# A change to a kernel

A Trainium2 kernel in raw Bass. Each change is traced through the code before it is run; then its result is given, and at the end why.

## The inputs

From the reference program:

~~~python
D_MODEL = 1024
BATCH = 1
SEQ = 128
DEPTH = 2
DEC_BATCH = 1
DEC_SEQ = 1024
PAST_LEN = 128
GRID_W = 64
EPS = 1e-6
N_BRANCH = 3
FN_WIDTH = D_MODEL // 4
FN_GROUPS = 4
POOL_WINDOWS = (2, 4, 8, 16)
POOL_WIDTH = D_MODEL // 4
POOL_GC = POOL_WIDTH // len(POOL_WINDOWS)
N_HEADS = 8
QK_NOPE = D_MODEL // 16
QK_ROPE = D_MODEL // 32
V_DIM = D_MODEL // 16
Q_RANK = D_MODEL // 4
KV_RANK = D_MODEL // 8
ATT_WIDTH = N_HEADS * V_DIM
ROPE_THETA = 10000.0
Q_BLOCK = 128
IN_SIZES = (FN_WIDTH, FN_WIDTH, POOL_WIDTH, POOL_WIDTH, Q_RANK, KV_RANK, QK_ROPE, ATT_WIDTH, N_BRANCH * D_MODEL)
IN_WIDTH = sum(IN_SIZES)
kernel_name = "hybrid_fourier_pool_mla_diffusion_step"
_drawn_inputs = setup_inputs
def setup_inputs(seed: int = 0) -> dict:
    key = jax.random.key(seed)
    ks = jax.random.split(key, 24)
    f32 = jnp.float32
    def nrm(k, shape, s):
        return jax.random.normal(k, shape, f32) * s
    return {
        'x_prompt': nrm(ks[0], (BATCH, SEQ, D_MODEL), 1.0),
        'x_sample': nrm(ks[1], (DEC_BATCH, DEC_SEQ, D_MODEL), 1.0),
        'cache_ckv': nrm(ks[2], (DEC_BATCH, DEPTH, PAST_LEN, KV_RANK), 1.0),
        'cache_krope': nrm(ks[3], (DEC_BATCH, DEPTH, PAST_LEN, QK_ROPE), 1.0),
        'c': nrm(ks[4], (DEC_BATCH, D_MODEL), 1.0),
        'c_ctx': nrm(ks[5], (D_MODEL,), 1.0),
        'norm_g': 1.0 + nrm(ks[6], (DEPTH, D_MODEL), 0.02),
        'w_mod': nrm(ks[7], (DEPTH, D_MODEL, 3 * D_MODEL), 0.5 * D_MODEL ** -0.5),
        'b_mod': nrm(ks[8], (DEPTH, 3 * D_MODEL), 0.01),
        'w_in': nrm(ks[9], (DEPTH, D_MODEL, IN_WIDTH), D_MODEL ** -0.5),
        'pool_w': nrm(ks[10], (DEPTH, len(POOL_WINDOWS), POOL_GC, POOL_GC), POOL_GC ** -0.5),
        'pool_scale': 1.0 + nrm(ks[11], (DEPTH, POOL_WIDTH), 0.02),
        'q_norm_g': 1.0 + nrm(ks[12], (DEPTH, Q_RANK), 0.02),
        'w_q_up': nrm(ks[13], (DEPTH, Q_RANK, N_HEADS * (QK_NOPE + QK_ROPE)), Q_RANK ** -0.5),
        'kv_norm_g': 1.0 + nrm(ks[14], (DEPTH, KV_RANK), 0.02),
        'w_kv_up': nrm(ks[15], (DEPTH, KV_RANK, N_HEADS * (QK_NOPE + V_DIM)), KV_RANK ** -0.5),
        'w_br_a': nrm(ks[16], (DEPTH, FN_WIDTH, D_MODEL), FN_WIDTH ** -0.5),
        'w_br_b': nrm(ks[17], (DEPTH, POOL_WIDTH, D_MODEL), POOL_WIDTH ** -0.5),
        'w_br_c': nrm(ks[18], (DEPTH, ATT_WIDTH, D_MODEL), ATT_WIDTH ** -0.5),
        'w_out': nrm(ks[19], (DEPTH, D_MODEL, D_MODEL), D_MODEL ** -0.5),
        'final_norm_g': 1.0 + nrm(ks[20], (D_MODEL,), 0.02),
    }
def setup_inputs(seed=0):
    import zlib
    import numpy as np
    out = dict(_drawn_inputs(seed))
    spreads = {}
    factors = {'cache_ckv': 8.0,
     'cache_krope': 8.0,
     'norm_g': 2.944,
     'b_mod': 3.979,
     'pool_scale': 8.0,
     'q_norm_g': 8.0,
     'w_q_up': 2.746,
     'kv_norm_g': 2.918,
     'final_norm_g': 2.947}
    for name, (base, spread) in spreads.items():
        noise = np.random.default_rng([zlib.crc32(name.encode()), seed]).standard_normal(out[name].shape)
        drawn = base * np.exp(spread * noise) if base else spread * noise
        out[name] = __import__('jax').numpy.asarray(drawn.astype(out[name].dtype))
    for name, factor in factors.items():
        out[name] = (out[name] * factor).astype(out[name].dtype)
    return out
~~~

## The kernel

This version passes the check below. Parts that the changes do not touch are left out, as marked.

~~~python
import numpy as np
from concourse import mybir
from concourse.alu_op_type import AluOpType as ALU
F32 = mybir.dt.float32
F32R = mybir.dt.float32r
ACT = mybir.ActivationFunctionType
AX = mybir.AxisListType
P = 128
D = 1024
DEPTH = 2
SEQ = 128
LAT = 1024
PAST = 128
TOK = LAT + SEQ
TT = TOK // P
KF = D // P
CH = 384
NCH = TOK // CH
CT = CH // P
HEADS = 8
NOPE, ROPE, VDIM = 64, 32, 64
QR, KVR = 256, 128
KEYS = LAT + PAST + SEQ
# ... lines 24 to 27 left out
COL_AIN, COL_AZ, COL_BIN, COL_BZ, COL_Q, COL_KV, COL_CZ, COL_G = 0, 256, 512, 768, 1024, 1280, 1440, 1952
# ... lines 29 to 35 left out
def make_tables():
# ... lines 37 to 57 left out
    chan = np.zeros((P, 3, P))
# ... lines 59 to 117 left out
    for key, first, banks, count in phases:
# ... lines 119 to 122 left out
GATE_ROWS = 17
BRANCH_TILES = ((0, 2), (2, 4), (4, 8))
LATER = [(0, m) for m in range(16, 24)] + [(l, m) for l in range(1, DEPTH) for m in range(24)]
# ... lines 126 to 132 stand in the diff
TILES = HEADS * TT
GROUPS = 5
K_CHUNKS = ((0, 512), (512, 1024), (1024, 1280))
# ... lines 136 to 139 left out
    return h * (3 * TT - 2) + 3 * j + c
STEPS = TILES + 3
PE_STEP = (("turn", 0), ("score", 0), ("mix", 0), ("turn", 1), ("score", 1), ("mix", 1),
# ... lines 143 to 148 stand in the diff
    h, j = divmod(s, TT)
    if j in (3, 5, 7) and h < HEADS:
        slots[1], slots[2] = (h, (j - 3) // 2, (0, 1)), (h, (j - 3) // 2, (2, 3, 4))
    if j in (4, 6, 8) and h < HEADS:
# ... lines 153 to 188 left out
def hybrid_step(nc, x_prompt, x_sample, cache_ckv, cache_krope, c, c_ctx, norm_g, w_mod, b_mod, w_in,
# ... lines 190 to 196 left out
        def put(self, name, shape, dt=F32):
            t = nc.alloc_sbuf_tensor_at(name, [P] + shape, dt, offset=self.at)
            self.at += (4 * int(np.prod(shape)) + 31) // 32 * 32
            assert self.at <= self.end, name
            return t
    SZ_BR, SZ_RAW, SZ_XY, SZ_R2, SZ_WS, SZ_S = 36864, 16384, 73728, 36864, 16384, 17408
    at = base
# ... lines 204 to 207 left out
    def region(name):
        return Region(*starts[name])
# ... lines 210 to 221 left out
    const.at = r.end
# ... lines 223 to 257 left out
    raw = region("raw").put("raw", [4, KF, P])
    r = region("xy")
    XH = r.put("xn_high", [KF, TOK], F32R)
    XL = r.put("xn_low", [KF, TOK], F32R)
    r = region("xy")
    qhatT = r.put("qhatT", [2, TOK])
# ... lines 264 to 277 left out
    kvk = r.put("kvk", [KS, KVW])
    binp = r.put("pool_in", [2, POOLW])
# ... lines 280 to 289 stand in the diff
    r = region("s")
    wq_raw = r.put("wq_raw", [2, HEADS * (NOPE + ROPE)])
    wkv = r.put("wkv", [HEADS * P])
    ckvT = r.put("ckvT", [KEYS])
    wq = r.put("wq_head", [2, 2, P])
# ... lines 295 to 309 left out
    PS = nc.alloc_psum_tensor("ps", [P, 8, 512], F32)
    sems = {}
    def S(name):
        if name not in sems:
            sems[name] = nc.alloc_semaphore(name)
        return sems[name]
    bank_full = [S(f"bank_full{b}") for b in range(8)]
    bank_free = [S(f"bank_free{b}") for b in range(8)]
    raw_in = [S(f"raw_in{s}") for s in range(4)]
    SMALL = 16 * 13
    attn = attention_items()
    def item(l, phase, n):
        first, banks, start = plan[(l, phase)]
        return first + n % banks, start[n % banks] + n // banks
    def pe_takes(pe, l, phase, n):
        b, use = item(l, phase, n)
        if use:
            pe.wait_ge(bank_free[b], use)
        return b
    def filled(eng, l, phase, n):
        b, use = item(l, phase, n)
        eng.wait_ge(bank_full[b], use + 1)
        return b
    def read_out(eng, l, phase, n):
        b, use = item(l, phase, n)
        eng.wait_ge(bank_free[b], use + 1)
    units = []
    unit_at = {}
    def unit(key, srcs, split, release):
# ... lines 339 to 344 stand in the diff
        nonlocal n_split
        unit(key, srcs, n_split, None)
        split_plan.append((unit_at[key], dest, last_in.get(dest)))
        last_in[dest] = release
        n_split += 1
    def wcols(w, l, c0, width=P):
        return w[l].rearrange("(k p) n -> p k n", p=P)[:, :, c0:c0 + width]
    for m in range(16):
        unit(("mod", 0, m), [(0, KF, wcols(w_mod, 0, m * P))], None, (0, "mod", m))
    for l in range(DEPTH):
        for u, (c0, width) in enumerate(TOK_UNITS):
            split_unit(("tok", l, u), [(0, KF, wcols(w_in, l, c0, width))], 2 + u if u < 2 else 4 + u,
                       (l, "tok", (TT if u < 2 else 2 * TT) - 1))
        last_in[0] = (l, "tok", 2 * TT - 1)
# ... lines 359 to 366 stand in the diff
        for u in range(8):
            split_unit(("out", l, u), [(0, KF, wcols(w_out, l, u * P))], (0, 1, 2, 3, 4, 5, 0, 1)[u],
# ... lines 369 to 373 left out
    for n, (srcs, _, _) in enumerate(units):
        arrivals[n % 4] += 16 * len(srcs)
        arrived_at.append(arrivals[n % 4])
    def split_dest(d):
        if d >= 6:
# ... lines 379 to 384 stand in the diff
    def turned_place(m, gg, part):
        h, j = divmod(m, TT)
        if j == 8:
            return PTp[:, part:part + 1, :]
# ... lines 389 to 396 left out
    def load_units(sp, lo, hi):
        for n in range(lo, hi):
            srcs = units[n][0]
            if n >= 4:
                _, k, release = units[n - 4]
                if k is not None:
                    sp.wait_ge(S("split_low"), k + 1)
                elif len(release) == 1:
                    sp.wait_ge(S("mod_sum"), release[0])
                else:
                    filled(sp, *release)
            for k0, k1, src in srcs:
                sp.dma_start(raw_unit(n)[:, k0:k1, :], src).then_inc(raw_in[n % 4], 16)
# ... lines 410 to 430 left out
    def _(sp):
# ... lines 432 to 453 left out
        for l in range(DEPTH):
            for ch in range(NCH):
                low_done(sp, KF * ((l * NCH) + ch + 1))
                sl = slice(ch * CH, (ch + 1) * CH)
                sp.dma_start(park_hi[:, :, sl], XH[:, :, sl].bitcast(F32)).then_inc(S("parked"), 16)
                sp.dma_start(park_lo[:, :, sl], XL[:, :, sl].bitcast(F32)).then_inc(S("parked"), 16)
# ... lines 460 to 465 left out
            sp.dma_start(wkv[:], w_kv_up[l]).then_inc(S("small_in"), 16)
# ... lines 467 to 480 left out
            sp.dma_start(new_krope[0, l], kvk[:, 9, KVR:KVR + ROPE]).then_inc(S("stored"), 16)
            sp.wait_ge(S("parked"), 16 * 6 * (l + 1))
# ... lines 483 to 490 stand in the diff
                sl = slice(0, TOK) if ch is None else slice(ch * CH, (ch + 1) * CH)
# ... lines 492 to 498 stand in the diff
            back(XL, park_lo, 4, 6, "xn_back")
# ... lines 500 to 506 stand in the diff
                    load_branch(sp, l, u - 1)
                load_units(sp, at_unit, unit_at[("gate", l, u)] + 1)
                at_unit = max(at_unit, unit_at[("gate", l, u)] + 1)
# ... lines 510 to 519 left out
            if l + 1 == DEPTH:
                sp.dma_start(finalB[:], final_norm_g.rearrange("(a d) -> a d", a=1).broadcast_to([P, D])).then_inc(S("final_in"), 16)
# ... lines 522 to 535 left out
    def _(act):
        a = nc.scalar
        def split_high(key):
            k = split_k[key]
            n, dest, free_after = split_plan[k]
            arrived(act, n)
            if free_after:
                filled(act, *free_after)
            a.activation(split_dest(dest)[:, 0], raw_unit(n), ACT.Copy).then_inc(S("split_high"), 1)
        def squares(l, ch, out=xhat):
# ... lines 546 to 562 left out
        def norm_values(l, ch, f0, f1):
            for f in range(f0, f1):
# ... lines 565 to 571 left out
                for i, (cond, c0, c1) in enumerate(parts):
                    ins = a.activation(vtmp[:, n % 3, c0:c1], PS[:, b, c0:c1], ACT.Identity,
                                       bias=modT[:, l % 2, f, cond:cond + 1], scale=scaleT[:, f, cond:cond + 1])
                    if i == len(parts) - 1:
                        ins.then_inc(bank_free[b], 1)
# ... lines 577 to 585 left out
        for l in range(DEPTH):
# ... lines 587 to 615 left out
            for u in range(10):
# ... lines 617 to 621 left out
                for ch in range(NCH):
# ... lines 623 to 634 left out
                    ins.then_inc(bank_free[b], 1)
            act.wait_ge(S("parked"), 16 * 6 * (l + 1))
            for n in range(6):
                b = filled(act, l, "turn", 4 + n)
                kt, ch = n // 3, n % 3
                a.activation(qhatT[:, kt, ch * CH:(ch + 1) * CH], PS[:, b, 0:CH], ACT.Copy).then_inc(bank_free[b], 1)
            for s in range(KS):
                b = filled(act, l, "val", s)
                a.activation(V[:, s, :], PS[:, b, :], ACT.Copy).then_inc(bank_free[b], 1)
            for n in range(12):
                b = filled(act, l, "seq", n)
                a.activation(XR[:, n % 2, :, n // 2, :], PS[:, b, 0:256].rearrange("p (c m) -> p c m", c=2),
                             ACT.Copy).then_inc(bank_free[b], 1)
            def exps(m, c):
                if c == 0:
                    act.wait_ge(S("negmax"), l * TILES + m + 1)
# ... lines 651 to 655 left out
                a.activation((P0, P1)[m % 2][:, c * CH:c * CH + w], PS[:, b, 0:w], ACT.Exp,
                             bias=negmax[:, m % 2:m % 2 + 1], accum_out=partsum[:, m % 2, c:c + 1])\
                    .then_inc(bank_free[b], 1)
            def turned_high(m, gg):
# ... lines 660 to 671 left out
                if gg == n - 1:
                    if j < 8 and j % 2 == 0 and h * 4 + j // 2 >= 2:
                        hh, gr = divmod(h * 4 + j // 2 - 2, 4)
                        act.wait_ge(S("gated"), (l * HEADS + hh) * GROUPS + gr + 1)
                    if j == 8 and h:
                        act.wait_ge(S("gated"), (l * HEADS + h) * GROUPS)
                    ins = a.activation(sums_place(m), PS[:, b, CH:CH + P], ACT.Copy)
                ins.then_inc(S("pt_high"), 1)
            def lift(hh, gr):
# ... lines 681 to 683 left out
                if l * HEADS * GROUPS + G:
                    act.wait_ge(S("gated"), l * HEADS * GROUPS + G)
# ... lines 686 to 688 left out
            def beside_high(kind, h, i):
                if kind == "q":
                    sl = slice(i * CH, (i + 1) * CH)
                    read_out(act, l, "attn", attn[(kind, h, i)])
                    if h >= 2 and i == 0:
                        filled(act, l, "score", (h - 1) * (3 * TT - 2) - 1)
                    a.activation(qT[:, h % 2, 0, sl], qtmp[:, i % 2, :], ACT.Copy).then_inc(S("q_high"), 1)
                elif kind == "k":
                    b = filled(act, l, "attn", attn[(kind, h, i)])
                    c0, c1 = K_CHUNKS[i]
                    a.activation(kT[0:NOPE, h % 2, 0, c0:c1], PS[0:NOPE, b, 0:c1 - c0], ACT.Copy)\
                        .then_inc(S("k_high"), 1)
            def values_high(pair, part):
                k0, k1 = VALUE_PARTS[part]
                if pair:
                    filled(act, l, "mixed", 2 * pair * GROUPS - 2 + part)
                else:
                    for n in (KS - 2, KS - 1):
# ... lines 707 to 717 stand in the diff
                for c in range(3):
                    if turned(s - 1, c) is not None:
                        turned_high(s - 1, turned(s - 1, c))
                    if s < TILES and c < parts(s):
                        exps(s, c)
                    if c == 0 and s:
                        for it in beside(s - 1):
                            if it[0] == "q":
                                beside_high(*it)
                for it in beside(s):
                    if it[0] == "k":
# ... lines 729 to 734 stand in the diff
            def branch_weights_high(u):
                k0, k1 = BRANCH_TILES[u // KF]
# ... lines 737 to 746 stand in the diff
                sl = slice(ch * CH, (ch + 1) * CH)
                if ch == 0 and j == 0:
# ... lines 749 to 751 left out
                a.activation(XH[:, j, sl], Y[:, j, sl], ACT.Copy).then_inc(S("y_high"), 1)
            for n in range(24):
                if n == KF:
# ... lines 755 to 757 left out
                    act.wait_ge(S("gated"), HEADS * GROUPS * (l + 1))
# ... lines 759 to 767 left out
                for ch in range(NCH):
# ... lines 769 to 771 left out
                    a.activation(sig[:, ch, :], PS[:, b, 0:CH], ACT.Sigmoid).then_inc(bank_free[b], 1)
# ... lines 773 to 801 left out
    def _(pool):
        g = nc.gpsimd
        def split_low(key):
            k = split_k[key]
            n, dest, _ = split_plan[k]
            pool.wait_ge(S("split_high"), k + 1)
            d = split_dest(dest)
            g.tensor_tensor(d[:, 1], raw_unit(n), d[:, 0].bitcast(F32), ALU.subtract).then_inc(S("split_low"), 1)
        def norm_low(l, ch, f0=0, f1=KF):
            for f in range(f0 + f0 % 2, f1, 2):
# ... lines 812 to 814 left out
                g.tensor_tensor(XL[:, f, sl], vtmp[:, (ch * KF + f) % 3, :], XH[:, f, sl].bitcast(F32),
                                ALU.subtract).then_inc(S("xn_low_even"), 1)
# ... lines 817 to 820 left out
        for l in range(DEPTH):
# ... lines 822 to 830 left out
            def pool_windows(kt, step):
# ... lines 832 to 834 left out
                if step == 0:
# ... lines 836 to 838 left out
                    g.tensor_tensor(winA[:, 1:w], x[:, 0:w - 1], x[:, 1:w], ALU.add).then_inc(S("window"), 1)
                    pool.wait_ge(S("window"), nw + 1)
                    lo = 64 if kt == 0 else 0
                    g.tensor_tensor(winB[lo:, 2:w - 1], winA[lo:, 1:w - 2], winA[lo:, 3:w], ALU.add).then_inc(S("window"), 1)
                else:
                    pool.wait_ge(S("window"), nw)
                    g.tensor_tensor(winA[:, 4:w - 3], winB[:, 2:w - 5], winB[:, 6:w - 1], ALU.add).then_inc(S("window"), 1)
                    pool.wait_ge(S("window"), nw + 1)
                    g.tensor_tensor(winB[64:, 8:w - 7], winA[64:, 4:w - 11], winA[64:, 12:w - 3], ALU.add)\
                        .then_inc(S("window"), 1)
                pool.wait_ge(S("window"), nw + 2)
            for u in range(2, 10):
# ... lines 851 to 857 stand in the diff
                        pool.wait_ge(S(name), value)
            def values_low(pair, part):
                own_done()
                done["v_ready"] += 1
                pool.wait_ge(S("v_high"), l * HEADS + 2 * pair + part + 1)
                k0, k1 = VALUE_PARTS[part]
                g.tensor_tensor(vh[:, k0:k1, 1:3, :], pair_values(pair, k0, k1), vh[:, k0:k1, 0:4:3, :].bitcast(F32),
                                ALU.subtract).then_inc(S("v_ready"), 1)
            def q_low(h, i):
                own_done()
                done["q_low"] += 1
                pool.wait_ge(S("q_high"), (l * HEADS + h) * 3 + i + 1)
                sl = slice(i * CH, (i + 1) * CH)
                g.tensor_tensor(qT[:, h % 2, 1, sl], qtmp[:, i % 2, :], qT[:, h % 2, 0, sl].bitcast(F32), ALU.subtract)\
                    .then_inc(S("q_low"), 1)
            def gated(hh, gr):
# ... lines 874 to 880 left out
                pool.wait_ge(S("pt_high"), l * HEADS * (3 * TT - 2) + score_item(m, gg) + 1)
                sums = rinvT[rows, gr % 2, :] if gr < 4 else rinvTp[rows, :]
                g.tensor_tensor(x, sums, x, ALU.mult).then_inc(S("scaled"), 1)
                pool.wait_ge(S("scaled"), l * HEADS * GROUPS + G + 1)
                read_out(pool, l, "mixed", G)
                g.tensor_tensor(x, mixed_out[rows, 0:w], x, ALU.mult).then_inc(S("gated"), 1)
# ... lines 887 to 891 left out
            for s in range(STEPS):
# ... lines 893 to 896 left out
                if group:
                    gated(*group)
# ... lines 899 to 904 stand in the diff
                pool.wait_ge(S("wbr_high"), l * 3 * KF + u + 1)
                g.tensor_tensor(wbr_low[:, u % 2, 0:k1 - k0, :], wbr[:, u % 2, 0:k1 - k0, :],
                                wbr_high[:, u % 2, 0:k1 - k0, :].bitcast(F32), ALU.subtract).then_inc(S("wbr_low"), 1)
            def merged(u, ch):
                q = 3 * (u - KF) + ch
                sl = slice(ch * CH, (ch + 1) * CH)
                read_out(pool, l, "branch", 3 * u + ch)
                if u < 2 * KF:
                    read_out(pool, l, "branch", 3 * (u - KF) + ch)
# ... lines 914 to 921 stand in the diff
                    for ch in (range(NCH) if u >= KF else ()):
                        merged(u, ch)
                if u + 1 < 24:
                    branch_weights_low(u + 1)
# ... lines 926 to 932 stand in the diff
                for t in range(TT):
                    n = p * TT + t
                    if l + 1 < DEPTH and p == 3 and t in (1, 2):
                        split_low(("tok", l + 1, t - 1))
# ... lines 937 to 947 left out
    def _(dve):
        v = nc.vector
        def norm_factors(l, ch):
            gch = l * NCH + ch
            dve.wait_ge(S("squares"), CT * (gch + 1))
            v.tensor_scalar(ssq[:], ssq[:], 1.0 / D, EPS, ALU.mult, ALU.add).then_inc(S("mean_sq"), 1)
# ... lines 954 to 968 left out
        def norm_dve(l, ch, f0=0, f1=KF):
            for f in range(f0, f1):
# ... lines 971 to 975 left out
                v.tensor_copy(XH[:, f, sl], vtmp[:, n % 3, :]).then_inc(S("xn_high"), 1)
# ... lines 977 to 980 left out
        def later_modulation(n):
            l, m = LATER[n]
            b = filled(dve, 0, *later_item(n))
            if n:
                dve.wait_ge(S("mod_ready"), n)
            v.tensor_reduce(mod_pair[:], PS[:, b, 0:2 * P].rearrange("p (c m) -> p c m", c=2), AX.X, ALU.add)\
                .then_inc(bank_free[b], 1)
            read_out(dve, 0, *later_item(n))
            v.tensor_tensor(modT[:, l % 2, m, :], mod_pair[:], vecT[:, 24 * l + m:24 * l + m + 1].broadcast_to([P, 2]),
                            ALU.add).then_inc(S("mod_ready"), 1)
# ... lines 991 to 1023 left out
        for l in range(DEPTH):
# ... lines 1025 to 1070 left out
            def head_weights(h):
# ... lines 1072 to 1074 left out
                c0 = h * (NOPE + ROPE)
# ... lines 1076 to 1081 left out
                ins.then_inc(S("wq_ready"), 1)
# ... lines 1083 to 1085 left out
            def pool_edges(kt):
                dve.wait_ge(S("window"), 6 * l + (2 if kt == 0 else 6))
# ... lines 1088 to 1093 left out
                for hf, wn in ((0, winA), (1, winB)):
                    rows = slice(64 * hf, 64 * hf + 64)
                    x = binp[rows, kt, PAD:POOLW - PAD]
                    v.scalar_tensor_tensor(x, wn[rows, PAD:POOLW - PAD], 1.0 / WINDOWS[2 * kt + hf], x, ALU.mult,
                                           ALU.subtract).then_inc(S("pooled"), 1)
            pool_edges(0)
            pool_edges(1)
            for n in range(6):
                kt, ch = n // 3, n % 3
                b = filled(dve, l, "pool", n)
                if n == 0:
                    read_out(dve, l, "feat", 6 * 3 - 1)
                x = BR[:, 2 + kt, ch * CH:(ch + 1) * CH]
                v.scalar_tensor_tensor(x, PS[:, b, 0:CH], vecT[:, 64 + 2 * l + kt:65 + 2 * l + kt], x, ALU.mult, ALU.mult)\
# ... lines 1108 to 1121 stand in the diff
            v.tensor_tensor(U[:, 5], ss[:, 3], ss[:, 1], ALU.subtract)
            v.tensor_tensor(atok[:, 2], dd[:, 1], dd[:, 3], ALU.subtract).then_inc(S("dft8"), 1)
            v.tensor_tensor(atok[:, 3], dd[:, 1], dd[:, 3], ALU.add).then_inc(S("dft8"), 1)
# ... lines 1125 to 1129 left out
            v.scalar_tensor_tensor(U[:, 3], atok[:, 3], -half, dd[:, 2], ALU.mult, ALU.subtract).then_inc(S("dft8"), 1)
            v.scalar_tensor_tensor(U[:, 7], atok[:, 3], -half, dd[:, 2], ALU.mult, ALU.add).then_inc(S("dft8"), 1)
            for n in range(4):
# ... lines 1133 to 1136 left out
                v.tensor_copy(kT[NOPE:, 1, 0, sl], PS[NOPE:, b, 0:w]).then_inc(S("kr_high"), 1)
# ... lines 1138 to 1141 left out
                ins.then_inc(bank_free[b], 1)
            def beside_dve(kind, h, i):
                b = filled(dve, l, "attn", attn[(kind, h, i)])
                if kind == "q":
                    n = (l * HEADS + h) * 3 + i
                    if n > 1:
                        dve.wait_ge(S("q_low"), n - 1 if i else n)
                    sl = slice(i * CH, (i + 1) * CH)
                    v.tensor_tensor(qtmp[:, i % 2, :], PS[:, b, 0:CH], q_scale[:, sl], ALU.mult).then_inc(bank_free[b], 1)
                elif kind == "k":
                    c0, c1 = K_CHUNKS[i]
# ... lines 1153 to 1158 stand in the diff
                z = BR[:, kt, 0:LAT].rearrange("p (m r) -> p r m", r=8)
                pb = PS[:, b, :].rearrange("p (r m) -> p r m", r=4)
                if part == 0:
# ... lines 1162 to 1165 left out
                        ins = v.tensor_tensor(z[:, 5 + r3, :], pb[:, 1 + r3, ::-1], z[:, 5 + r3, :], ALU.mult)
                else:
# ... lines 1168 to 1176 stand in the diff
                v.tensor_reduce(partmax[:, m % 2, c:c + 1], PS[:, b, 0:w], AX.X, ALU.max).then_inc(S("partmax"), 1)
            def negmaxes(m):
                dve.wait_ge(S("partmax"), l * HEADS * (3 * TT - 2) + score_item(m, parts(m) - 1) + 1)
# ... lines 1180 to 1183 left out
            def turned_low(m, gg):
                b = filled(dve, l, "attn", attn[("t", m, gg)])
                dve.wait_ge(S("pt_high"), l * HEADS * (3 * TT - 2) + score_item(m, gg) + 1)
                n = parts(m)
                v.tensor_tensor(turned_place(m, gg, 1), PS[:, b, 0:n * P].rearrange("p (k c) -> p k c", k=n),
                                turned_place(m, gg, 0).bitcast(F32), ALU.subtract).then_inc(bank_free[b], 1)
# ... lines 1190 to 1198 left out
            def unmix(hh, gr):
# ... lines 1200 to 1205 left out
                v.tensor_tensor(mixed_out[rows, 0:w], PS[rows, b, 0:w], mixed_out[rows, 0:w], ALU.add)\
                    .then_inc(bank_free[b], 1)
            maxes(0, 0)
            maxes(0, 1)
            for s in range(STEPS):
# ... lines 1211 to 1213 left out
                for what, c in DVE_STEP:
# ... lines 1215 to 1223 left out
                    if what == "low" and turned(s - 1, c) is not None:
                        turned_low(s - 1, turned(s - 1, c))
                h, j = divmod(s, TT)
# ... lines 1227 to 1232 stand in the diff
                v.tensor_tensor(XL[:, j, sl], Y[:, j, sl], XH[:, j, sl].bitcast(F32), ALU.subtract)\
                    .then_inc(S("y_low"), 1)
            def branch_tile_low(k):
# ... lines 1236 to 1238 left out
            def gated_product(u, ch):
# ... lines 1240 to 1249 left out
                v.tensor_tensor(dst, PS[:, b, 0:CH], sig[:, ch, :], ALU.mult).then_inc(bank_free[b], 1)
            for u in range(3 * KF):
# ... lines 1252 to 1258 left out
                if u == GATE_ROWS:
                    for n in range(4):
                        b = filled(dve, l, "gbc", n)
                        v.tensor_copy(gateB[:, n // 2, (n % 2) * 512:(n % 2) * 512 + 512], PS[:, b, :])\
                            .then_inc(bank_free[b], 1)
# ... lines 1264 to 1272 stand in the diff
                read_out(dve, l, "branch", n)
                sl = slice(ch * CH, (ch + 1) * CH)
# ... lines 1275 to 1281 left out
            for p in range(4):
                for t in range(TT):
# ... lines 1284 to 1287 left out
                    v.tensor_tensor(tmpw[:, n % 2, :], PS[:, b, 0:256], gateB[:, int(t == 8), p * 256:(p + 1) * 256],
                                    ALU.mult).then_inc(bank_free[b], 1)
# ... lines 1290 to 1293 left out
                        if t in NORM_IN_OUT:
                            norm_dve(l + 1, *NORM_IN_OUT[t])
# ... lines 1296 to 1303 stand in the diff
                final_rows(2)
    @block.tensor
    def _(pe):
        mm = nc.tensor.matmul
# ... lines 1308 to 1311 left out
        def mod_item(m):
# ... lines 1313 to 1317 left out
            ins.then_inc(bank_full[b], 1)
        def mod_rows(n):
            b = pe_takes(pe, 0, *later_item(n))
            pe.wait_ge(S("mod_sum"), 16 * (n + 1))
            for cond in range(2):
                ins = nc.tensor.transpose(PS[:, b, cond * P:(cond + 1) * P], mod_sums[:, n % 2, cond, :], ident[:])
            ins.then_inc(bank_full[b], 1)
        def norm_turn(l, ch, f0, f1):
            if f0 == 0:
                pe.wait_ge(S("xhat"), 9 * l + CT * (ch + 1))
            for f in range(f0, f1):
# ... lines 1329 to 1331 left out
                ins.then_inc(bank_full[b], 1)
        pe.wait_ge(S("ident_in"), 16)
        pe.wait_ge(S("vec_in"), 16 * 6)
        nc.tensor.transpose(PS[:, 6, 0:84], vec_rows[0:84, :], ident[0:84, 0:84]).then_inc(bank_full[6], 1)
# ... lines 1336 to 1342 left out
        ins.then_inc(bank_full[6], 1)
        norm_turn(0, 0, 0, KF)
        for l in range(DEPTH):
            for p in range(2):
                pe.wait_ge(S("split_low"), split_k[("tok", l, 5 if p else 1)] + 1)
                for t in range(TT):
# ... lines 1349 to 1358 left out
                    ins.then_inc(bank_full[b], 1)
            def columns(phase, l, u, ch, n):
                b = pe_takes(pe, l, phase, n)
                sl = slice(ch * CH, (ch + 1) * CH)
                weights = split_dest(split_plan[split_k[(phase, l, u)]][1])
                for k in range(KF):
                    ins = three_pass(PS[:, b, 0:CH], weights[:, 0, k, :], weights[:, 1, k, :], XH[:, k, sl],
                                     XL[:, k, sl], k == 0, k == KF - 1)
                ins.then_inc(bank_full[b], 1)
            def pool_products():
                pe.wait_ge(S("small_in"), SMALL * (l + 1))
                for n in range(6):
# ... lines 1371 to 1376 left out
                    ins.then_inc(bank_full[b], 1)
            for u in range(10):
                if u == 8:
                    pool_products()
                pe.wait_ge(S("split_low"), split_k[("feat", l, u)] + 1)
# ... lines 1382 to 1384 left out
            def turn_keys(first, c0):
                for n in range(4):
# ... lines 1387 to 1389 left out
                    ins.then_inc(bank_full[b], 1)
            turn_keys(0, 0)
            for n in range(6):
# ... lines 1393 to 1396 left out
                ins.then_inc(bank_full[b], 1)
# ... lines 1398 to 1401 left out
            for s in range(KS):
                b = pe_takes(pe, l, "val", s)
                mm(PS[:, b, :], ckvT[:, s * P:(s + 1) * P], wv, start=True, stop=True).then_inc(bank_full[b], 1)
            pe.wait_ge(S("dft_in"), 32 * (l + 1))
            pe.wait_ge(S("dft8"), 8 * (l + 1))
            for n in range(12):
# ... lines 1408 to 1411 left out
                if r in (0, 4):
                    ins = mm(out, U[:, r // 4, ks], seq_dft[:, 6 + r // 4, :], start=True, stop=True)
                elif r == 5:
                    ins = mm(out, atok[:, 8, ks], seq_dft[:, 8, :], start=True, stop=True)
                else:
# ... lines 1417 to 1422 stand in the diff
            for n in range(6):
                kt, part = n // 3, n % 3
                b = pe_takes(pe, l, "chan", n)
                if part == 0:
                    mm(PS[:, b, :], cd, XR[:, kt, 0, 0:4, :], start=True, stop=False)
                    ins = mm(PS[:, b, :], sd, XR[:, kt, 1, 0:4, :], start=False, stop=True)
                elif part == 1:
                    for q in range(4):
                        out = PS[:, b, q * P:(q + 1) * P]
                        mm(out, cd, XR[:, kt, 0, 4 - q, :], start=True, stop=False)
                        ins = mm(out, nsd if q else sd, XR[:, kt, 1, 4 - q, :], start=False, stop=True)
# ... lines 1434 to 1452 stand in the diff
                if j % CT == 0 and c == 0:
                    pe.wait_ge(S("q_low"), (l * HEADS + h) * 3 + j // CT + 1)
# ... lines 1455 to 1461 left out
                three_pass(PS[:, b, 0:P if j == 8 else CH], qT[:, u, 0, qs], qT[:, u, 1, qs], kT[:, u, 0, ks],
                           kT[:, u, 1, ks], True, True).then_inc(bank_full[b], 1)
            def turn(m, gg):
# ... lines 1465 to 1469 left out
                if gg == parts(m) - 1:
                    pe.wait_ge(S("sum_inv"), l * TILES + m + 1)
                    ins = nc.tensor.transpose(PS[:, b, CH:CH + P], sum_inv[:, m % 2:m % 2 + 1].broadcast_to([P, P]), ident[:])
                ins.then_inc(bank_full[b], 1)
            def mix(hh, gr, kts):
                G = hh * GROUPS + gr
                if kts[0] == 0:
                    pe_takes(pe, l, "mixed", G)
                    if gr in (0, 4):
                        pe.wait_ge(S("v_ready"), l * HEADS + 2 * (hh // 2) + (1 if gr == 0 else 2))
                w = 2 * P if gr < 4 else P
                b = item(l, "mixed", G)[0]
                for kt in kts:
# ... lines 1483 to 1489 left out
                    last = kt == 8 or gr == 4
                    vhl = vh[:, sl, 2 * (hh % 2):2 * (hh % 2) + 2, :].rearrange("p a v -> p (a v)")
                    mm(PS[:, b, 0:w], vhl, xh, start=(kt == 0 or gr == 4), stop=False)
# ... lines 1493 to 1507 stand in the diff
                        turn(s - 1, turned(s - 1, c))
                    if what == "mix" and mix_slots(s)[c]:
                        mix(*mix_slots(s)[c])
                for it in beside(s):
                    beside_pe(*it)
            def gate_rows(n):
                cond, hf = n // 2, n % 2
                if n == 0:
                    pe.wait_ge(S("mod_ready"), 8 if l == 0 else len(LATER))
# ... lines 1517 to 1521 left out
                ins.then_inc(bank_full[b], 1)
            for u in range(3 * KF):
                for n in (later(u - 1) if l == 0 and u else ()):
                    mod_rows(n)
                pe.wait_ge(S("split_low"), split_k[("gate", l, u)] + 1)
# ... lines 1527 to 1535 stand in the diff
                    gate_rows(3)
                k0, k1 = BRANCH_TILES[u // KF]
# ... lines 1538 to 1540 left out
                for ch in range(NCH):
# ... lines 1542 to 1546 left out
                    ins.then_inc(bank_full[b], 1)
            for p in range(4):
                pe.wait_ge(S("split_low"), split_k[("out", l, 2 * p + 1)] + 1)
                w = (ws[:, 0:2], bs[:, 0:2], bs[:, 2:4], ws[:, 0:2])[p]
                for t in range(TT):
                    if p == 0 and t % CT == 0:
                        y_low_done(pe, l, t // CT)
                    b = pe_takes(pe, l, "out", p * TT + t)
                    sl = slice(t * P, (t + 1) * P)
                    for k in range(KF):
# ... lines 1557 to 1565 stand in the diff
_INS = ["x_prompt", "x_sample", "cache_ckv", "cache_krope", "c", "c_ctx", "norm_g", "w_mod", "b_mod", "w_in",
        "pool_w", "pool_scale", "q_norm_g", "w_q_up", "kv_norm_g", "w_kv_up", "w_br_a", "w_br_b", "w_br_c",
        "w_out", "final_norm_g"]
# ... lines 1569 to 1590 left out
~~~

## The check

Each version is built for the chip and then run in the instruction-level simulator with its race detector on. The run must end, and the outputs must be finite and agree with the reference within bounds. A version can fail by a data race, a semaphore race, a deadlock, NaN or inf, wrong values, a read of memory that it has not written, or a refusal by the build. The simulator fills memory that was never written with NaN and refuses most reads of bytes that still belong to an earlier tile.

## Change 1, to the kernel above

~~~diff
--- before.py
+++ after.py
@@ -126,7 +126,8 @@
 NORM_IN_OUT = {5: (0, 0, 3), 6: (0, 3, 6), 7: (0, 6, 8)}
 NORM_IN_ROWS = {1: 1, 4: 2}
 def later(u):
-    return range(len(LATER) * u // (3 * KF), len(LATER) * (u + 1) // (3 * KF))
+    units = 3 * KF - 2
+    return range(len(LATER) * min(u, units) // units, len(LATER) * min(u + 1, units) // units)
 def later_item(n):
     n0 = later(GATE_ROWS)[0]
     return ("later", n) if n < n0 else ("last", n - n0)
@@ -143,6 +144,7 @@
            ("turn", 2), ("score", 2), ("mix", 2))
 DVE_STEP = (("beside", 0), ("unmix", 0), ("low", 0), ("sum", 0), ("max", 0), ("low", 1),
             ("max", 1), ("low", 2))
+GATE_STEPS = (TILES - TT + 2, TILES - TT + 4)
 BESIDE_STEPS = (1, 2, 3, 4, 5, 6)
 def mix_slots(s):
     slots = [None, None, None]
@@ -280,10 +282,11 @@
     r = region("r2")
     PT = r.put("probsT", [2, 2, 9, 2 * P], F32R)
     ws = region("ws").put("split_ws", [2, 2, KF, P], F32R)
-    r = region("ws")
+    ws_raw = region("ws").put("ws_raw", [2, 2, KF, P])
+    r = region("raw")
     dft_sd = r.put("dft_sd", [8, 256])
     U = r.put("dft_u", [8, 256])
-    r = region("ws")
+    r = region("raw")
     P1 = r.put("probs1", [TOK])
     vh = r.put("head_values", [KS, 4, VDIM], F32R)
     PTp = r.put("probsT_prompt", [2, P], F32R)
@@ -339,6 +342,7 @@
         unit_at[key] = len(units)
         units.append((srcs, split, release))
     n_split = 0
+    in_place = {}
     split_plan = []
     last_in = {}
     def split_unit(key, srcs, dest, release):
@@ -359,8 +363,11 @@
         for u, c0 in enumerate(FEAT_COLS):
             split_unit(("feat", l, u), [(0, KF, wcols(w_in, l, c0))], 2 + u if u < 2 else u % 2, (l, "feat", 3 * u + 2))
         for u in range(3 * KF):
-            split_unit(("gate", l, u), [(0, KF, wcols(w_in, l, COL_G + (u // KF) * D + (u % KF) * P))],
-                       u % 2, (l, "gate", 3 * u + 2))
+            for uu in {0: (0, 1), 1: ()}.get(u, (u,)):
+                split_unit(("gate", l, uu), [(0, KF, wcols(w_in, l, COL_G + (uu // KF) * D + (uu % KF) * P))],
+                           uu % 2, (l, "gate", 3 * uu + 2))
+                if uu < 2:
+                    in_place[unit_at[("gate", l, uu)]] = uu
             for n in (later(u) if l == 0 else ()):
                 lm, m = LATER[n]
                 unit(("later", n), [(0, KF, wcols(w_mod, lm, m * P))], None, (16 * (n + 1),))
@@ -379,6 +386,8 @@
             return wlat[:, :, :, P * (d - 6):min(P * (d - 5), LATENT)]
         return ws[:, d] if d < 2 else bs[:, d - 2]
     def raw_unit(n):
+        if n in in_place:
+            return ws_raw[:, in_place[n], 1]
         return raw[:, n % 4, :, 0:units[n][0][0][2].shape[-1]]
     split_no = {u: k for k, (u, _, _) in enumerate(split_plan)}
     split_k = {key: split_no[n] for key, n in unit_at.items() if n in split_no}
@@ -483,8 +492,8 @@
             filled(sp, l, "feat", 29)
             sp.dma_start(seq_dft[:], tab["seq_dft"]).then_inc(S("dft_in"), 16)
             sp.dma_start(chan_dft[:], tab["chan_dft"]).then_inc(S("dft_in"), 16)
-            load_units(sp, unit_at[("gate", l, 0)], unit_at[("gate", l, 0)] + 4)
             filled(sp, l, "attn", attn[("k", HEADS - 1, 2)])
+            load_units(sp, unit_at[("gate", l, 0)], unit_at[("gate", l, 1)] + 1)
             for u in range(2):
                 load_branch(sp, l, u)
             def back(full, parked, k0, k1, name, ch=None):
@@ -492,7 +501,7 @@
                 sp.dma_start(full[:, k0:k1, sl].bitcast(F32), parked[:, k0:k1, sl]).then_inc(S(name), 16)
             filled(sp, l, "score", (HEADS - 1) * (3 * TT - 2) - 1)
             sp.wait_ge(S("v_ready"), HEADS * (l + 1))
-            back(XH, park_hi, 0, KF, "xn_back")
+            back(XH, park_hi, 0, KF, "xn_high_back")
             back(XL, park_lo, 3, 4, "xn_back")
             filled(sp, l, "score", HEADS * (3 * TT - 2) - 1)
             back(XL, park_lo, 0, 3, "xn_back")
@@ -500,7 +509,8 @@
             filled(sp, l, "attn", attn[("t", TILES - 2, 2)])
             for ch in range(NCH):
                 back(XL, park_lo, 6, KF, f"xn_back{ch}", ch)
-            at_unit = unit_at[("gate", l, 0)] + 4
+            at_unit = unit_at[("gate", l, 1)] + 1
+            filled(sp, l, "mixed", HEADS * GROUPS - 1)
             for u in range(2, 3 * KF):
                 if u > 2:
                     filled(sp, l, "branch", 3 * (u - 3) + 2)
@@ -707,11 +717,12 @@
                         read_out(act, l, "val", n)
                     filled(act, l, "seq", 11)
                 a.activation(vh[:, k0:k1, 0:4:3, :], pair_values(pair, k0, k1), ACT.Copy).then_inc(S("v_high"), 1)
+            for i in range(3):
+                beside_high("k", 0, i)
             values_high(0, 0)
             values_high(0, 1)
-            for kind in "kq":
-                for i in range(3):
-                    beside_high(kind, 0, i)
+            for i in range(3):
+                beside_high("q", 0, i)
             for s in range(STEPS):
                 if s and mixed_in(s - 1):
                     lift(*mixed_in(s - 1))
@@ -729,6 +740,8 @@
                         beside_high(*it)
                 if new_values(s):
                     values_high(*new_values(s))
+                if s in GATE_STEPS:
+                    split_high(("gate", l, GATE_STEPS.index(s)))
             lift(*mixed_in(STEPS - 1))
             def branch_tile_high(k):
                 a.activation(branch_high(k), BR[:, k, :], ACT.Copy).then_inc(S("br_high"), 1)
@@ -737,10 +750,8 @@
                 act.wait_ge(S(f"branch_in{u % 2}"), 16 * (l * 3 * KF // 2 + u // 2 + 1))
                 a.activation(wbr_high[:, u % 2, 0:k1 - k0, :], wbr[:, u % 2, 0:k1 - k0, :], ACT.Copy)\
                     .then_inc(S("wbr_high"), 1)
-            split_high(("gate", l, 0))
             act.wait_ge(S("q_low"), HEADS * 3 * (l + 1))
             branch_tile_high(0)
-            split_high(("gate", l, 1))
             branch_tile_high(1)
             branch_weights_high(0)
             def y_high(ch, j):
@@ -851,7 +862,8 @@
                 split_low(("feat", l, u))
                 if u in (2, 4, 5):
                     pool_windows(*{2: (0, 0), 4: (1, 0), 5: (1, 1)}[u])
-            done = {"window": 6 * (l + 1), "q_low": l * HEADS * 3, "v_ready": l * HEADS, "gated": l * HEADS * GROUPS}
+            done = {"window": 6 * (l + 1), "q_low": l * HEADS * 3, "v_ready": l * HEADS, "gated": l * HEADS * GROUPS,
+                    "split_low": split_k[("feat", l, 9)] + 1}
             def own_done():
                 for name, value in done.items():
                     if value:
@@ -899,6 +911,10 @@
                 for kind, hh, i in beside(s):
                     if kind == "q":
                         q_low(hh, i)
+                if s in GATE_STEPS:
+                    own_done()
+                    split_low(("gate", l, GATE_STEPS.index(s)))
+                    done["split_low"] += 1
             own_done()
             def branch_weights_low(u):
                 k0, k1 = BRANCH_TILES[u // KF]
@@ -914,8 +930,6 @@
                 else:
                     pool.wait_ge(S("y_sum"), 48 * l + q - 23)
                 g.tensor_tensor(Y[:, u % KF, sl], Y[:, u % KF, sl], prod[:, q % 2, :], ALU.add).then_inc(S("y_sum"), 1)
-            split_low(("gate", l, 0))
-            split_low(("gate", l, 1))
             branch_weights_low(0)
             for u in range(24):
                 if u < 23:
@@ -926,7 +940,7 @@
                 if u + 2 < 24:
                     split_low(("gate", l, u + 2))
             split_low(("out", l, 0))
-            split_low(("out", l, 1))
+            pool.wait_ge(S("split_low"), split_k[("out", l, 1)] + 1)
             for u in (2, 3):
                 split_low(("out", l, u))
             for p in range(4):
@@ -1108,14 +1122,14 @@
                     .then_inc(bank_free[b], 1)
             filled(dve, l, "feat", 29)
             dve.wait_ge(S("parked"), 16 * 6 * (l + 1))
+            for n in range(4):
+                b = filled(dve, l, "turn", n)
+                w = min(CH, KEYS - CH * n)
+                v.tensor_copy(ckvT[:, CH * n:CH * n + w], PS[:, b, 0:w]).then_inc(bank_free[b], 1)
             ss, dd = dft_sd[:, 0:4, :], dft_sd[:, 4:8, :]
             half = 0.5 ** 0.5
             v.tensor_tensor(ss, atok[:, 0:4, :], atok[:, 4:8, :], ALU.add).then_inc(S("dft8"), 1)
             v.tensor_tensor(dd, atok[:, 0:4, :], atok[:, 4:8, :], ALU.subtract).then_inc(S("dft8"), 1)
-            for n in range(4):
-                b = filled(dve, l, "turn", n)
-                w = min(CH, KEYS - CH * n)
-                v.tensor_copy(ckvT[:, CH * n:CH * n + w], PS[:, b, 0:w]).then_inc(bank_free[b], 1)
             dve.wait_ge(S("dft8"), 8 * l + 2)
             v.tensor_tensor(atok[:, 0:2, :], ss[:, 0:2], ss[:, 2:4], ALU.add).then_inc(S("dft8"), 1)
             v.tensor_tensor(U[:, 4], ss[:, 0], ss[:, 2], ALU.subtract)
@@ -1153,6 +1167,8 @@
                     dve.wait_ge(S("k_high"), (l * HEADS + h) * 3 + i + 1)
                     v.tensor_tensor(kT[0:NOPE, h % 2, 1, c0:c1], PS[0:NOPE, b, 0:c1 - c0],
                                     kT[0:NOPE, h % 2, 0, c0:c1].bitcast(F32), ALU.subtract).then_inc(bank_free[b], 1)
+            for i in range(3):
+                beside_dve("k", 0, i)
             for n in range(6):
                 kt, part = n // 3, n % 3
                 b = filled(dve, l, "chan", n)
@@ -1168,9 +1184,8 @@
                     zp = BR[:, kt, LAT:TOK]
                     ins = v.tensor_tensor(zp, PS[:, b, 0:P], zp, ALU.mult)
                 ins.then_inc(bank_free[b], 1)
-            for kind in "kq":
-                for i in range(3):
-                    beside_dve(kind, 0, i)
+            for i in range(3):
+                beside_dve("q", 0, i)
             def maxes(m, c):
                 b = filled(dve, l, "score", score_item(m, c))
                 w = CH if parts(m) == 3 else P
@@ -1227,6 +1242,13 @@
                 if j == 7 and h + 2 < HEADS:
                     head_weights(h + 2)
             unmix(*mixed_in(STEPS - 1))
+            def split_low_beside(key):
+                k = split_k[key]
+                n, dest, _ = split_plan[k]
+                dve.wait_ge(S("split_high"), k + 1)
+                dve.wait_ge(S("split_low"), k)
+                d = split_dest(dest)
+                v.tensor_tensor(d[:, 1], raw_unit(n), d[:, 0].bitcast(F32), ALU.subtract).then_inc(S("split_low"), 1)
             def y_low(ch, j):
                 sl = slice(ch * CH, (ch + 1) * CH)
                 dve.wait_ge(S("y_high"), l * NCH * KF + Y_PIECES.index((ch, j)) + 1)
@@ -1264,9 +1286,10 @@
                 if u < 3 * KF - 1:
                     for ch in range(NCH):
                         gated_product(u, ch)
-            for ch, first, last in ((0, 0, KF - 1), (1, 0, KF - 1)):
-                for j in range(first, last):
+            for ch in range(2):
+                for j in range(KF - 1):
                     y_low(ch, j)
+            split_low_beside(("out", l, 1))
             for ch, pieces in ((0, (0, 1, 2)), (1, (3, 4, 5)), (2, (6,))):
                 gated_product(3 * KF - 1, ch)
                 n = 9 * KF - 3 + ch
@@ -1296,8 +1319,6 @@
                     if l + 1 == DEPTH and p == 3 and t in (4, 7):
                         final_rows((t - 4) // 3)
                 if l == 0 and p == 0:
-                    for n in later(3 * KF - 1):
-                        later_modulation(n)
                     dve.wait_ge(S("mod_ready"), len(LATER))
                     scales(1)
             if l + 1 == DEPTH:
@@ -1417,6 +1438,21 @@
                     mm(out, U[:, 2 * r, ks], seq_dft[:, r - 1, :], start=True, stop=False)
                     ins = mm(out, U[:, 2 * r + 1, ks], seq_dft[:, r + 2, :], start=False, stop=True)
                 ins.then_inc(bank_full[b], 1)
+            def beside_pe(kind, h, i):
+                it = attn[(kind, h, i)]
+                b = pe_takes(pe, l, "attn", it)
+                if kind == "q":
+                    if i == 0:
+                        pe.wait_ge(S("wq_ready"), l * HEADS + h + 1)
+                    sl = slice(i * CH, (i + 1) * CH)
+                    for k in range(2):
+                        ins = mm(PS[:, b, 0:CH], wq[:, h % 2, k, :], qhatT[:, k, sl], start=(k == 0), stop=(k == 1))
+                else:
+                    c0, c1 = K_CHUNKS[i]
+                    ins = mm(PS[0:NOPE, b, 0:c1 - c0], wkv[:, h * P:h * P + NOPE], ckvT[:, c0:c1], start=True, stop=True)
+                ins.then_inc(bank_full[b], 1)
+            for i in range(3):
+                beside_pe("k", 0, i)
             for n in range(10, 12):
                 read_out(pe, l, "seq", n)
             cd, sd, nsd = chan_dft[:, 0, :], chan_dft[:, 1, :], chan_dft[:, 2, :]
@@ -1434,19 +1470,6 @@
                 else:
                     mm(PS[:, b, 0:P], cd, XR[:, kt, 0, 5, :], start=True, stop=False)
                     ins = mm(PS[:, b, 0:P], sd, XR[:, kt, 1, 5, :], start=False, stop=True)
-                ins.then_inc(bank_full[b], 1)
-            def beside_pe(kind, h, i):
-                it = attn[(kind, h, i)]
-                b = pe_takes(pe, l, "attn", it)
-                if kind == "q":
-                    if i == 0:
-                        pe.wait_ge(S("wq_ready"), l * HEADS + h + 1)
-                    sl = slice(i * CH, (i + 1) * CH)
-                    for k in range(2):
-                        ins = mm(PS[:, b, 0:CH], wq[:, h % 2, k, :], qhatT[:, k, sl], start=(k == 0), stop=(k == 1))
-                else:
-                    c0, c1 = K_CHUNKS[i]
-                    ins = mm(PS[0:NOPE, b, 0:c1 - c0], wkv[:, h * P:h * P + NOPE], ckvT[:, c0:c1], start=True, stop=True)
                 ins.then_inc(bank_full[b], 1)
             def scores(m, c):
                 h, j = divmod(m, TT)
@@ -1493,15 +1516,31 @@
                     ins = mm(PS[:, b, 0:w], vhl, xl, start=False, stop=last)
                 if last:
                     ins.then_inc(bank_full[b], 1)
-            for n in range(6):
-                read_out(pe, l, "chan", n)
-            for kind in "kq":
-                for i in range(3):
-                    beside_pe(kind, 0, i)
+            for i in range(3):
+                beside_pe("q", 0, i)
             for c in range(3):
                 scores(0, c)
+            def gate_high(ch):
+                if ch == 0:
+                    pe.wait_ge(S("split_low"), split_k[("gate", l, 0)] + 1)
+                    pe.wait_ge(S("xn_high_back"), 16 * (l + 1))
+                b = pe_takes(pe, l, "gate", ch)
+                for part in range(2):
+                    for k in range(KF):
+                        mm(PS[:, b, 0:CH], ws[:, 0, part, k, :], XH[:, k, ch * CH:(ch + 1) * CH],
+                           start=(part == 0 and k == 0), stop=False)
+            def gate_low(ch):
+                b = item(l, "gate", ch)[0]
+                for k in range(KF):
+                    ins = mm(PS[:, b, 0:CH], ws[:, 0, 0, k, :], XL[:, k, ch * CH:(ch + 1) * CH], start=False,
+                             stop=(k == KF - 1))
+                ins.then_inc(bank_full[b], 1)
             for s in range(STEPS):
+                if s > TILES:
+                    gate_high(s - TILES)
                 for what, c in PE_STEP:
+                    if s == TILES and (what, c) == ("mix", 1):
+                        gate_high(0)
                     if what == "score" and s + 1 < TILES and c < parts(s + 1):
                         scores(s + 1, c)
                     if what == "turn" and turned(s - 1, c) is not None:
@@ -1527,9 +1566,11 @@
                 for ch in range(NCH):
                     if u == 0:
                         if ch == 0:
-                            pe.wait_ge(S("xn_back"), 64 * (l + 1))
+                            pe.wait_ge(S("xn_back"), 48 * (l + 1))
                         pe.wait_ge(S(f"xn_back{ch}"), 16 * (l + 1))
-                    columns("gate", l, u, ch, 3 * u + ch)
+                        gate_low(ch)
+                    else:
+                        columns("gate", l, u, ch, 3 * u + ch)
                     if u == GATE_ROWS:
                         gate_rows(ch)
                 if u == GATE_ROWS:
@@ -1557,9 +1598,6 @@
                         ins = three_pass(PS[:, b, 0:256], XH[:, k, sl], XL[:, k, sl], w[:, :, 0, k, :], w[:, :, 1, k, :],
                                          k == 0, k == KF - 1)
                     ins.then_inc(bank_full[b], 1)
-                    if l == 0 and p == 0 and t == 2:
-                        for n in later(3 * KF - 1):
-                            mod_rows(n)
                     if l + 1 < DEPTH and p == 3 and t in NORM_IN_OUT:
                         norm_turn(l + 1, *NORM_IN_OUT[t])
     block_cm.__exit__(None, None, None)
~~~

### Trace

1. The diff in order.
 - `later(u)`: divisor 24 becomes 22, clamped.
 - `GATE_STEPS = (65, 67)`, since TILES = 72 and TT = 9.
 - Layout: `ws_raw` over `ws`; `dft_sd`, `U`, `P1`, `vh`, `PTp` move from region `ws` to `raw`.
 - Units: gate 0 and gate 1 become adjacent and land in `ws_raw[:, uu, 1]`.
 - SP: loads only gates 0 and 1, after k(7,2); XH return gets semaphore `xn_high_back`; new wait on mixed 39.
 - ACT: head 0 k before values; gate splits at s = 65, 67.
 - Pool: gate splits in the steps, `done["split_low"]`; out 1 split moves to DVE.
 - DVE: ckvT copies before `ss`/`dd`; k before chan; `split_low_beside`; the last `later` block goes.
 - PE: k before chan, `read_out(chan)` removed, `gate_high`/`gate_low`, `xn_back` 48.

2. Space. `dft_sd` and `U` are 8*256*4 = 8192 bytes each, 16384 together, equal to SZ_RAW. The second view: `P1` 1152*4 = 4608, `vh` 10*4*64*4 = 10240, `PTp` 2*128*4 = 1024; total 15872. Both fit.

3. Does `dft_sd` overwrite raw data still being split? DVE passes `filled(dve, l, "feat", 29)`; PE filled it only after waiting for `split_low` of feat 9, and both splitters of each feat unit precede that count. SP loads no raw slot in between: gates 0 and 1 go to `ws_raw`. Closed.

4. Does `vh` overwrite `U` while PE reads it? `values_high(0, ...)` keeps `filled(act, l, "seq", 11)`, and PE waits for `dft8` before seq. `P1` is written by exps still later. Closed.

5. Are `P1`, `vh`, `PTp` dead when raw is reused? The next raw-slot load comes after `filled(sp, l, "mixed", HEADS * GROUPS - 1)`. That is the last mix; all turns from P1 and the reads of vh and PTp precede it on PE, and matmuls complete in program order by the Trainium skill's TensorE page. Closed.

6. In-place gates. The DMA writes `ws` half 1 of slot 0 or 1 after k(7,2) is full; feat 8 and 9, the last readers of ws, are finished by then. ACT waits for arrival and writes half 0; Pool waits for `split_high` and writes half 1 = raw − high at the same bytes. It is elementwise with unit step, so each element is read before its own write. The two views have the same shape [2,2,8,128] and offset. The last writer uses the F32R view. Closed.

7. Unit order for l = 0: gate0 = n, gate1 = n+1, later0 = n+2, later1 = n+3, gate2 = n+4. Gate2 waits for the split of gate0, and later0 and later1 wait for feat 8 and 9. SP loads later0, later1 and gate2 at u = 2 without a branch wait, so `mod_rows(0)` at PE u = 1 has its source coming. For l = 1 gate2 is n+2 and waits for feat 8. Split numbers stay in the order feat 9, gate 0, gate 1, gate 2.

8. `later`. LATER holds 8 + 24 = 32. later(0) = [0,1), later(16) = [23,24), later(17) = [24,26), later(21) = [30,32), later(22) and later(23) empty. Each has at most 2, as the two `mod_sums` slots want. PE handles later(u−1) at u, so items 30 and 31 come at u = 22; the removed blocks would iterate over nothing. `n0` becomes 24, so "later" has 24 items and "last" 8 instead of 22 and 10. The counts in `phases` are left out; whether they are derived from `later` cannot be seen.

9. Pool and ACT at s = 65. Does ACT need a `gated` that Pool gives only after s = 65? Its turned tile is m = 64, j = 1, where neither `gated` condition applies; `lift` needs only the previous groups. At s = 67, m = 66, j = 3, the same. SP's load needs k(7,2), issued beside head 6, before step 63. `own_done` waits for feat 9's split count, then +1 after each gate. No circle shows.

10. k before chan. PE reads `wkv` and `ckvT`, already used by val. Could ACT's write of `kT` hit bytes of XR, which chan still reads? Rows NOPE: of kT are filled by DVE before chan and must survive for all heads, while XR takes all 128 partitions; a shared column range would destroy the rope keys. DVE and ACT both put k before chan or values, so a third k waiting for a bank is served. One dependence stays: if attn and chan shared banks, `pe_takes` for k would wait for chan uses that come later. The bank table is left out.

11. Removal of `read_out(chan)`. DVE writes `qtmp` only after its six chan read-outs, and ACT writes `qT` after DVE reads q's bank. Scores follow on PE. So nothing written from q onward can overtake the XR reads. Closed.

12. DVE's early ckvT copies. Region s totals 6144 + 4096 + 5120 + 2048 = 17408 bytes, its whole size. `atok` is still live after the copies in the old order, so ckvT cannot cover it. PE's turns do not wait for `dft8` (that wait follows val). Closed.

13. gate_high. Calls: ch 0 at s = 72 in ("mix", 1), ch 1 at s = 73, ch 2 at s = 74. STEPS = 75, so all three occur once. Source waits: `split_low` for gate 0 and `xn_high_back` 16*(l+1), one DMA per layer. Products: high and low weights times XH, start only on the first, then gate_low adds high weights times XL with stop on the last. These are the three passes. `xn_back` now receives XL 3:4, 0:3 and 4:6, giving 48 per layer; the wait matches.

14. Are the gate banks free then? Scores of tile 71 are issued at s = 70 and read at s = 71, so sharing with score works. Sharing with mixed or attn, both still active, would deadlock or put a second start into an open group's bank. Three gate groups also need three different banks. The table is left out; no printed line contradicts three separate banks.

15. `split_low_beside(("out", l, 1))`. It waits for split_high k+1 and split_low k, so Pool's out 0 increment precedes it; Pool then waits for k+1 before out 2. The two incrementers are fully ordered. Can DVE stall before `gated_product(23)`? Out 0 on Pool needs merges up to u = 22, whose products are issued earlier by DVE. ACT's out 1 split needs gate 71, which PE computes with banks freed by sigmoids; those need only products of u = 22. The place of ACT's out splits is left out; if they followed the last `y_high`, it would hang, but nothing printed puts them there. The two SBUF inputs start in the same quadrant, so the Trainium skill's VectorE page names no hang.

16. Weighing. No printed line gives a fault. The riskiest new access is the DMA of gates 2 and on into raw over `P1` and `vh`, closed by `filled(sp, l, "mixed", HEADS * GROUPS - 1)`; the in-place split is closed by `split_high` and `done`. What remains is the unseen bank table, where a clash would appear as a deadlock. The forecast is a pass.

Verdict before the run: it passes the check (chance of passing: 75 in 100).

### Result

The version passed the check. It also gave the right result on a Trainium2 chip.

## Why change 1 passed

A near version failed with a data race:

~~~text
RaceCondition: Serialization hazard (Pool instruction with Q7 core 4 reading SBUF partitions 64-79 then Pool instruction with Q7 core 0 reading SBUF partitions 64-79): the earlier instruction is Pool instruction #145 and engine Pool is only synchronized with Pool instructions through #144 when the current instruction issues; two Q7 cores both reading, or both writing, the same 16 SBUF partitions at the same time can corrupt data and hang the Pool engine (seen on trn2 hardware). Make the Pool engine wait for the earlier instruction's completion before it issues the current one.
Earlier instruction:
[cut]
~~~

From that version to this one:

~~~diff
--- before.py
+++ after.py
@@ -863,5 +863,6 @@
                 if u in (2, 4, 5):
                     pool_windows(*{2: (0, 0), 4: (1, 0), 5: (1, 1)}[u])
-            done = {"window": 6 * (l + 1), "q_low": l * HEADS * 3, "v_ready": l * HEADS, "gated": l * HEADS * GROUPS}
+            done = {"window": 6 * (l + 1), "q_low": l * HEADS * 3, "v_ready": l * HEADS, "gated": l * HEADS * GROUPS,
+                    "split_low": split_k[("feat", l, 9)] + 1}
             def own_done():
                 for name, value in done.items():
@@ -914,4 +915,5 @@
                     own_done()
                     split_low(("gate", l, GATE_STEPS.index(s)))
+                    done["split_low"] += 1
             own_done()
             def branch_weights_low(u):
~~~

The place where it could most easily have broken is Pool's gate split, moved from after the attention loop into it. `split_low(("gate", l, GATE_STEPS.index(s)))` covers all partitions from start 0, so core 4 reads 64-79. The `gated` operands take `rows`; for an odd head these likely start at partition 64, as an odd head's high part of `vh` goes to the upper 64 output rows, so core 0 reads 64-79. GATE_STEPS is 65 and 67, inside head 7's tiles, so such a group can follow the split.

Queue order does not hold the cores together: the Trainium skill's GPSIMD page says consecutive Pool instructions are not a barrier. The message adds that two cores reading the same 16 partitions is itself a hazard, and demands a wait on the earlier completion.

The near version lacked only the `"split_low"` entry in `done` and `done["split_low"] += 1`. Its `own_done()` therefore waited for other Pool semaphores, and Pool was synchronized only through #144, not #145. With both lines, the next `own_done()` also waits for the gate split just issued. The pair is likely gate 0's split, then a `gated` multiply; the message is cut, and the start of `gated`, where `own_done()` would be called, is left out. In the kernel before the change the gate splits stood after the loop's closing `own_done()`.

The trace in hindsight. The pass rests chiefly on steps 3 to 6, 11, 13 and 15, which order the moved buffers, the in-place splits, the split gate sums and the DVE split. Step 9 notes that `own_done` waits for "feat 9's split count, then +1 after each gate", but tests it only for a circle of waits. What that count prevents, two Q7 cores reading the same partitions, was not raised anywhere, so the riskiest place was closed without its reason. Steps 8, 10, 14 and 15 rested on left-out lines: the phase and bank table, the place of `XR` and `kT`, and the place of ACT's out splits. The pass settles these doubts for the simulator, and the chip gave the right result.

To carry over. When a full-partition Pool instruction is moved among Pool instructions that start at partition 64, check that Pool waits for the completion of the earlier one before the later one issues, even where both only read the shared partitions.
